# Start of the expert phase: activation-table warm-up and earlier transpose and copy of the second pair's tokens on the tensor, scalar and vector engines

A Trainium2 kernel in raw Bass, reviewed for correctness before it was run.

## The reference

~~~python
import jax, jax.numpy as jnp
from jax import lax
import numpy as np
D_MODEL = 1024
BATCH = 1
SEQ = 512
DEPTH = 1
EXPAND = 2
D_MIX = EXPAND * D_MODEL
HEAD_DIM = 64
D_SSM = D_MIX // 2
D_ATT = D_MIX - D_SSM
H_SSM = D_SSM // HEAD_DIM
H_ATT = D_ATT // HEAD_DIM
SSM_GROUPS = 2
SSM_HPG = H_SSM // SSM_GROUPS
D_STATE = 128
CONV_K = 4
CONV_DIM = D_SSM + 2 * SSM_GROUPS * D_STATE
SSD_CHUNK = 128
DT_MIN = 0.001
DT_MAX = 0.1
ATT_BLOCK = 128
N_EXPERT_GROUPS = 4
EXPERTS_PER_GROUP = 8
N_EXPERTS = N_EXPERT_GROUPS * EXPERTS_PER_GROUP
D_EXPERT = D_MODEL // 4
TOP_K_IN_GROUP = 2
EPS = 1e-6
OFF_Z = 0
OFF_XBC = OFF_Z + D_SSM
OFF_DT = OFF_XBC + CONV_DIM
OFF_Q = OFF_DT + H_SSM
OFF_K = OFF_Q + D_ATT
OFF_V = OFF_K + D_ATT
OFF_F = OFF_V + D_ATT
IN_COLS = OFF_F + H_ATT
kernel_name = "hybrid_ssd_fox_hmoe"
def rmsnorm(x, w):
    xf = x.astype(jnp.float32)
    y = xf * lax.rsqrt(jnp.mean(xf * xf, axis=-1, keepdims=True) + EPS)
    return (y * w.astype(jnp.float32)).astype(x.dtype)
def causal_dwconv(u, w, b):
    out = lax.conv_general_dilated(
        u, w[:, None, :].astype(u.dtype), window_strides=(1,), padding=[(CONV_K - 1, 0)],
        dimension_numbers=('NWC', 'WIO', 'NWC'), feature_group_count=u.shape[-1])
    return out + b.astype(u.dtype)
def ssd_chunked(xs, dt, A, Bm, Cm, d_skip):
    b, s = xs.shape[0], xs.shape[1]
    nc, L = s // SSD_CHUNK, SSD_CHUNK
    G, R, P, N = SSM_GROUPS, SSM_HPG, HEAD_DIM, D_STATE
    X = xs.astype(jnp.float32).reshape(b, nc, L, G, R, P)
    dtc = dt.astype(jnp.float32).reshape(b, nc, L, G, R)
    Bc = Bm.astype(jnp.float32).reshape(b, nc, L, G, N)
    Cc = Cm.astype(jnp.float32).reshape(b, nc, L, G, N)
    a = dtc * A.astype(jnp.float32).reshape(G, R)
    cum = jnp.cumsum(a, axis=2)
    Xdt = X * dtc[..., None]
    cum_t = jnp.moveaxis(cum, 2, -1)
    causal = jnp.tril(jnp.ones((L, L), dtype=bool))
    seg = cum_t[..., :, None] - cum_t[..., None, :]
    decay = jnp.exp(jnp.where(causal, seg, -jnp.inf))
    CB = jnp.einsum('bclgn,bcsgn->bcgls', Cc, Bc)
    y_diag = jnp.einsum('bcgls,bcgrls,bcsgrp->bclgrp', CB, decay, Xdt)
    decay_to_end = jnp.exp(cum[:, :, -1:] - cum)
    states = jnp.einsum('bclgn,bclgr,bclgrp->bcgrpn', Bc, decay_to_end, Xdt)
    chunk_decay = jnp.exp(cum[:, :, -1])
    def step(h, inp):
        dec, st = inp
        return dec[..., None, None] * h + st, h
    h0 = jnp.zeros((b, G, R, P, N), jnp.float32)
    _, h_in = lax.scan(step, h0, (jnp.moveaxis(chunk_decay, 1, 0), jnp.moveaxis(states, 1, 0)))
    h_in = jnp.moveaxis(h_in, 0, 1)
    y_off = jnp.einsum('bclgn,bcgrpn,bclgr->bclgrp', Cc, h_in, jnp.exp(cum))
    y = y_diag + y_off + X * d_skip.astype(jnp.float32).reshape(G, R)[:, :, None]
    return y.reshape(b, s, G * R * P).astype(xs.dtype)
def forgetting_attention(q, k, v, log_f):
    b, s, h, d = q.shape
    nb = s // ATT_BLOCK
    scale = 1.0 / np.sqrt(d).astype(np.float32)
    qt = jnp.transpose(q, (0, 2, 1, 3))
    kt = jnp.transpose(k, (0, 2, 1, 3))
    vt = jnp.transpose(v, (0, 2, 1, 3))
    c = jnp.transpose(jnp.cumsum(log_f, axis=1), (0, 2, 1))
    qb = jnp.moveaxis(qt.reshape(b, h, nb, ATT_BLOCK, d), 2, 0)
    cqb = jnp.moveaxis(c.reshape(b, h, nb, ATT_BLOCK), 2, 0)
    k_pos = jnp.arange(s)
    def one_block(args):
        qi, cq, blk = args
        q_pos = blk * ATT_BLOCK + jnp.arange(ATT_BLOCK)
        logits = jnp.einsum('bhqd,bhkd->bhqk', qi, kt).astype(jnp.float32) * scale
        logits = logits + cq[..., :, None] - c[:, :, None, :]
        logits = jnp.where(k_pos[None, :] <= q_pos[:, None], logits, -jnp.inf)
        p = jax.nn.softmax(logits, axis=-1)
        return jnp.einsum('bhqk,bhkd->bhqd', p.astype(vt.dtype), vt)
    out = lax.map(one_block, (qb, cqb, jnp.arange(nb)))
    out = jnp.moveaxis(out, 0, 2).reshape(b, h, s, d)
    return jnp.transpose(out, (0, 2, 1, 3)).reshape(b, s, h * d)
def hierarchical_moe(x, w_rg, b_rg, w_re, b_re, w_gate, w_up, w_down):
    xf = x.astype(jnp.float32)
    grp_logits = xf @ w_rg.astype(jnp.float32) + b_rg.astype(jnp.float32)
    grp_prob = jax.nn.softmax(grp_logits, axis=-1)
    g_star = jnp.argmax(grp_logits, axis=-1)
    p_g = jnp.take_along_axis(grp_prob, g_star[..., None], axis=-1)
    exp_logits = (xf @ w_re.astype(jnp.float32) + b_re.astype(jnp.float32)).reshape(
        x.shape[0], x.shape[1], N_EXPERT_GROUPS, EXPERTS_PER_GROUP)
    sel = jnp.take_along_axis(exp_logits, g_star[..., None, None], axis=2)[..., 0, :]
    top_val, top_idx = lax.top_k(sel, TOP_K_IN_GROUP)
    w2 = jax.nn.softmax(top_val, axis=-1) * p_g
    expert_id = g_star[..., None] * EXPERTS_PER_GROUP + top_idx
    gates = jnp.sum(jax.nn.one_hot(expert_id, N_EXPERTS, dtype=jnp.float32) * w2[..., None],
                    axis=-2).astype(x.dtype)
    def per_seq(args):
        xi, gi = args
        hid = jax.nn.silu(jnp.einsum('sd,edf->sef', xi, w_gate)) * jnp.einsum('sd,edf->sef', xi, w_up)
        return jnp.einsum('sef,se,efd->sd', hid, gi, w_down)
    return lax.map(per_seq, (x, gates))
def setup_inputs(seed: int = 0) -> dict:
    key = jax.random.key(seed)
    ks = jax.random.split(key, 24)
    f32 = jnp.float32
    nrm = lambda k, shp, sc: (jax.random.normal(k, shp, f32) * sc).astype(f32)
    gain = lambda k, shp: 1.0 + 0.05 * jax.random.normal(k, shp, f32)
    dt0 = jnp.exp(jax.random.uniform(ks[5], (DEPTH, H_SSM), f32, np.log(DT_MIN), np.log(DT_MAX)))
    return {
        "x": jax.random.normal(ks[0], (BATCH, SEQ, D_MODEL), f32),
        "norm_mix_w": gain(ks[1], (DEPTH, D_MODEL)),
        "w_in": nrm(ks[2], (DEPTH, D_MODEL, IN_COLS), D_MODEL ** -0.5),
        "conv_w": nrm(ks[3], (DEPTH, CONV_K, CONV_DIM), CONV_K ** -0.5),
        "conv_b": nrm(ks[4], (DEPTH, CONV_DIM), 0.01),
        "dt_bias": dt0 + jnp.log(-jnp.expm1(-dt0)),
        "a_log": jnp.log(jax.random.uniform(ks[6], (DEPTH, H_SSM), f32, 1.0, 16.0)),
        "d_skip": gain(ks[7], (DEPTH, H_SSM)),
        "ssm_norm_w": gain(ks[8], (DEPTH, D_SSM)),
        "q_norm_w": gain(ks[9], (DEPTH, HEAD_DIM)),
        "k_norm_w": gain(ks[10], (DEPTH, HEAD_DIM)),
        "fox_f_bias": 3.0 + 0.5 * jax.random.normal(ks[11], (DEPTH, H_ATT), f32),
        "att_out_norm_w": gain(ks[12], (DEPTH, D_ATT)),
        "w_out": nrm(ks[13], (DEPTH, D_MIX, D_MODEL), D_MIX ** -0.5),
        "norm_ffn_w": gain(ks[14], (DEPTH, D_MODEL)),
        "w_router_group": nrm(ks[15], (DEPTH, D_MODEL, N_EXPERT_GROUPS), D_MODEL ** -0.5),
        "b_router_group": nrm(ks[16], (DEPTH, N_EXPERT_GROUPS), 0.01),
        "w_router_expert": nrm(ks[17], (DEPTH, D_MODEL, N_EXPERTS), D_MODEL ** -0.5),
        "b_router_expert": nrm(ks[18], (DEPTH, N_EXPERTS), 0.01),
        "w_expert_gate": nrm(ks[19], (DEPTH, N_EXPERTS, D_MODEL, D_EXPERT), D_MODEL ** -0.5),
        "w_expert_up": nrm(ks[20], (DEPTH, N_EXPERTS, D_MODEL, D_EXPERT), D_MODEL ** -0.5),
        "w_expert_down": nrm(ks[21], (DEPTH, N_EXPERTS, D_EXPERT, D_MODEL), D_EXPERT ** -0.5),
    }
def reference(x, norm_mix_w, w_in, conv_w, conv_b, dt_bias, a_log, d_skip, ssm_norm_w,
              q_norm_w, k_norm_w, fox_f_bias, att_out_norm_w, w_out, norm_ffn_w,
              w_router_group, b_router_group, w_router_expert, b_router_expert,
              w_expert_gate, w_expert_up, w_expert_down):
    b, s = x.shape[0], x.shape[1]
    for l in range(DEPTH):
        h = rmsnorm(x, norm_mix_w[l])
        proj = h @ w_in[l]
        z = proj[..., OFF_Z:OFF_XBC]
        xbc = jax.nn.silu(causal_dwconv(proj[..., OFF_XBC:OFF_DT], conv_w[l], conv_b[l]))
        xs = xbc[..., :D_SSM]
        Bm = xbc[..., D_SSM:D_SSM + SSM_GROUPS * D_STATE]
        Cm = xbc[..., D_SSM + SSM_GROUPS * D_STATE:]
        dt = jax.nn.softplus(proj[..., OFF_DT:OFF_Q].astype(jnp.float32) + dt_bias[l].astype(jnp.float32))
        A = -jnp.exp(a_log[l].astype(jnp.float32))
        y_ssm = ssd_chunked(xs, dt, A, Bm, Cm, d_skip[l])
        y_ssm = rmsnorm(y_ssm * jax.nn.silu(z), ssm_norm_w[l])
        q = rmsnorm(proj[..., OFF_Q:OFF_K].reshape(b, s, H_ATT, HEAD_DIM), q_norm_w[l])
        k = rmsnorm(proj[..., OFF_K:OFF_V].reshape(b, s, H_ATT, HEAD_DIM), k_norm_w[l])
        v = proj[..., OFF_V:OFF_F].reshape(b, s, H_ATT, HEAD_DIM)
        log_f = jax.nn.log_sigmoid(proj[..., OFF_F:].astype(jnp.float32) + fox_f_bias[l].astype(jnp.float32))
        y_att = rmsnorm(forgetting_attention(q, k, v, log_f), att_out_norm_w[l])
        x = x + jnp.concatenate([y_ssm, y_att], axis=-1) @ w_out[l]
        x = x + hierarchical_moe(rmsnorm(x, norm_ffn_w[l]), w_router_group[l], b_router_group[l],
                                 w_router_expert[l], b_router_expert[l], w_expert_gate[l],
                                 w_expert_up[l], w_expert_down[l])
    return x
_drawn_inputs = setup_inputs
def setup_inputs(seed=0):
    import zlib
    import numpy as np
    out = dict(_drawn_inputs(seed))
    spreads = {}
    factors = {'conv_b': 4.764, 'b_router_group': 7.827, 'b_router_expert': 6.448}
    for name, (base, spread) in spreads.items():
        noise = np.random.default_rng([zlib.crc32(name.encode()), seed]).standard_normal(out[name].shape)
        drawn = base * np.exp(spread * noise) if base else spread * noise
        out[name] = __import__('jax').numpy.asarray(drawn.astype(out[name].dtype))
    for name, factor in factors.items():
        out[name] = (out[name] * factor).astype(out[name].dtype)
    return out
~~~

## The kernel before

This version passed the check below.

Parts that the change does not touch are left out, as marked.

~~~python
from contextlib import ExitStack
import concourse.bass as bass
from concourse import mybir
ALU = mybir.AluOpType
ACT = mybir.ActivationFunctionType
AX = mybir.AxisListType.X
F32 = mybir.dt.float32
F32R = mybir.dt.float32r
BF16 = mybir.dt.bfloat16
I32 = mybir.dt.int32
P = 128
D = 1024
T = 512
TC = T // P
KC = D // P
H = 16
HD = 64
DS = 1024
CONV_K = 4
OFF_Z, OFF_XBC = 0, DS
OFF_DT = OFF_XBC + DS + 512
OFF_Q = OFF_DT + H
OFF_K = OFF_Q + DS
OFF_V = OFF_K + DS
OFF_F = OFF_V + DS
NG, NEG = 4, 8
NE = NG * NEG
DE = 256
EPS = 1e-6
MASKED = -1e30
CAP = 64
NPAIR = NE // 2
ROUNDS = T // CAP
NGU, NDN = 3, 4
AHEAD = 12
SWEPT = 2
NO_ROW = 4 * T
BLK = 512
RAW = 6
HL = 10
LOW_BY_DVE, LOW_BY_BOTH = 5 * 8 + HL, 11 * 8 + HL
BLOCKS = ([("z", 0), ("z", 1), ("xbc", 0), ("xbc", 1), ("xbc", 2), ("q", 0), ("q", 1), ("k", 0), ("k", 1),
           ("v", 0), ("v", 1), ("so", 0), ("so", 1), ("ao", 0), ("ao", 1)])
NSLOT = len(BLOCKS) * KC
N_Z, N_XBC, N_QK, N_V, N_SO, N_AO, N_END = 0, 8, 20, 36, 44, 52, 60
SSD_OUT = {3: (0, 1), 4: (2, 3), 5: (4, 5), 6: (6, 7)}
NFEAT = 12
NTR = 10
T_X, T_QK, T_SY, T_P, T_END = 8, 18, 34, 42, 106
NU = TC * H
NHP = H // 2
NSTEP = NU // 2
# ... lines 53 to 55 left out
CV_MIX, CV_SSM, CV_ATT, CV_TAP, CV_CB, CV_Q, CV_K, CV_FFN, CV_N = 0, 8, 16, 24, 72, 84, 85, 86, 94
def hybrid_layer(nc, x, norm_mix_w, w_in, conv_w, conv_b, dt_bias, a_log, d_skip, ssm_norm_w, q_norm_w, k_norm_w,
# ... lines 58 to 60 left out
    x2_dram = nc.dram_tensor("x2_rows", [T, D], F32).ap()
    slots_dram = nc.dram_tensor("slots", [T * NE, 4], I32).ap()
    slots_by_pos = slots_dram.rearrange("(s e) w -> s (e w)", e=NE)
    with ExitStack() as ctx:
        uid = [0]
        def sb(name, shape, dt=F32, where=ctx):
            return where.enter_context(nc.sbuf_tensor("s_" + name, shape, dt))
# ... lines 68 to 76 left out
        def sem(name):
            if name not in sems:
                sems[name] = ctx.enter_context(nc.semaphore(name))
# ... lines 80 to 99 left out
        m.update(overlay("region_t", 14,
# ... lines 101 to 108 left out
                         [("pad_r", [P, 5, T], F32), ("per_token", [P, 11, TC], F32), ("goh", [P, TC, NG], F32), ("gex", [P, TC, NG], F32),
                          ("desc", [P, NE], F32), ("E12", [P, 2, TC, NE], F32), ("t12", [P, 2, TC, NE], F32), ("occ", [P, TC, NE], F32)],
                         [("sg", [P, DE], F32), ("hid", [P, DE], F32), ("hidT", [P, 2, DE], F32), ("yrow", [P, 2, D], F32),
                          ("slot_rows", [P, NPAIR], I32), ("slot_scale", [P, 2, NPAIR], F32), ("slot", [P, 4, 4], I32)],
                         ))
# ... lines 114 to 139 left out
        x2T, pick, vals = m["x2T"], m["pick"], m["vals"]
        inv, gi, gm, zg, pg, m1, i1, m2, i2, e2, e21 = (m["per_token"][:, i, :] for i in range(11))
        goh, gex, desc = m["goh"], m["gex"], m["desc"]
        eid = sb("eid", [P, 2, TC])
# ... lines 144 to 151 left out
        ps = [ctx.enter_context(nc.psum_tensor(f"bank{i}", [P, 512], F32)) for i in range(8)]
# ... lines 153 to 160 left out
        V = X
# ... lines 162 to 195 left out
        def low_engine(what, i):
            if what == "w" and LOW_BY_DVE <= i < LOW_BY_BOTH:
                return "dve"
            return "dve" if i % 2 else "pool"
# ... lines 200 to 218 left out
        def slot_after(n, k):
            b, j = divmod(n, 4)
            i = b * KC + k + HL
            return [i] if j == 3 and i < NSLOT else []
        def unit(v):
            step, par = divmod(v, 2)
# ... lines 225 to 272 left out
        def load_gate_up(sp, p, b, wrap=False, parts=(0, 1, 2, 3)):
            e = p % NPAIR if wrap else p
            for half in range(2):
                for which, w in ((0, w_expert_gate), (1, w_expert_up)):
                    if 2 * half + which not in parts:
                        continue
                    src = w[0][bass.ds(e + half * NPAIR, 1)].rearrange("e (p k) f -> p (e k f)", p=P)
                    sp.dma_start(m[f"gu{b}"][:, half, which, :, :].rearrange("p k f -> p (k f)"), src).then_inc(sem(f"gu_in{b}"), 16)
        def load_last_gate_up(sp):
            p = NPAIR - 1
            for part in range(2):
                rows = slice(part * KC // 2, (part + 1) * KC // 2)
                for half in range(2):
                    for which, w in ((0, w_expert_gate), (1, w_expert_up)):
                        src = w[0][p + half * NPAIR].rearrange("(p k) f -> p k f", p=P)[:, rows, :]
                        sp.dma_start(m[f"gu{p % NGU}"][:, half, which, rows, :], src).then_inc(sem(f"gu_last{part}"), 16)
        def load_down(sp, p, b, wrap=False):
            e = p % NPAIR if wrap else p
# ... lines 291 to 419 left out
        def _(pool):
# ... lines 421 to 514 left out
            for n in range(N_SO, N_AO):
                for k in range(KC):
                    for s in attention_steps(n, k):
                        if s and s % TC == 0:
                            sum_squares(s // TC - 1)
                    for i in slot_after(n, k):
                        if low_engine("w", i) == "pool":
                            weight_low(pool, i)
                    if n == N_AO - 1 and k == 0:
                        sum_squares(NHP - 1)
            lows(KC * 13 + HL, NSLOT)
# ... lines 526 to 611 left out
        def _(act):
# ... lines 613 to 655 left out
            for n in range(N_Z, N_XBC):
                i = n - N_Z
                act.wait_ge(sem("pass_done"), n + 1)
                if i == 0:
                    act.wait_ge(sem("x_rstd"), 1)
                act.activation(zs[:, i % 4, (i // 4) * BLK:(i // 4 + 1) * BLK], pass_bank(n)[:], ACT.Silu, scale=rx[:, i % 4:i % 4 + 1])\
                    .then_inc(sem("z_silu"), 1)
                if i == 1:
# ... lines 664 to 674 left out
            def silu_x(f):
# ... lines 676 to 680 left out
                else:
                    dst = BC[:, f - 8, :]
                act.activation(dst, acc[:, f % 2, :], ACT.Silu).then_inc(sem("x_silu"), 1)
            for n in range(N_XBC, N_QK):
                f = n - N_XBC
# ... lines 686 to 769 left out
                    low_made(act, "yT", KC - 2)
                    low_made(act, "yT", KC - 1)
                act.activation(ysq[:], ps[7][:], ACT.Square).then_inc(sem("ay_squared"), 1)
            for i in range(8):
                n = N_V + i
                act.wait_ge(sem("pass_done"), n + 1)
                if i == 0:
                    act.wait_ge(sem("diag_done"), 4 * TC)
                    act.wait_ge(sem("y_skip"), TC)
                act.activation(V[:, i % 4, (i // 4) * BLK:(i // 4 + 1) * BLK], ps[n % 2][:], ACT.Copy).then_inc(sem("v_copied"), 1)
                for k in SSD_OUT.get(i, ()):
                    y_high(k)
                highs_after(n)
                if 2 <= i < 6:
                    y_square(i - 2)
                if i == 5:
                    rstd(yss[:], yln[:], rs_s[:], "y", DS)
                    act.wait_ge(sem("slots_cleared"), 16)
                    p_exp(0)
                    p_exp(1)
            for n in range(N_SO, N_AO):
                for k in range(KC):
                    for i in slot_after(n, k):
                        high(i)
                    for s in attention_steps(n, k):
                        if s + 1 < NSTEP:
                            p_exp(2 * s + 2)
                        pt_store(2 * s)
                        if s + 1 < NSTEP:
                            p_exp(2 * s + 3)
                        if s and s % TC == 0:
                            heads_out(s // TC - 1)
                    if n == N_AO - 1 and k == 0:
                        heads_out(NHP - 1)
            load_gate_up(act, 0, 0)
            load_down(act, 0, 0)
            for n in range(N_AO, N_AO + 4):
                act.wait_ge(sem("pass_done"), n + 1)
                if n == N_AO:
                    act.wait_ge(sem("ay_sums"), 1)
                    rstd(ps[4][:, 0:TC], aln[:], rs_a[:], "ya", DS)
                highs_after(n)
            def x2T_store(c):
                act.wait_ge(sem("x2_transposed"), 2 * c + 1)
                if c >= 2:
                    act.wait_ge(sem("logits_done"), c - 1)
                act.activation(x2T[:, c % 2, 0:4, :].rearrange("p k t -> p (k t)"), chunk_banks(c)[0][:], ACT.Copy)\
                    .then_inc(sem("x2T_front"), 1)
            for c in range(TC):
                act.wait_ge(sem("residual_added"), 12 + c + 1)
                if c == TC - 1:
                    x2T_store(c)
                act.activation(square_sink(c), zs[:, c, :], ACT.Square, accum_out=fss[:, c:c + 1]).then_inc(sem("f_squared"), 1)
                act.wait_ge(sem("f_squared"), c + 1)
                rstd(fss[:, c:c + 1], fln[:, c:c + 1], rf[:, c:c + 1], "f", D)
                if c < TC - 1:
                    x2T_store(c)
            act.wait_ge(sem("router_exponents"), 1)
            act.activation(gex[:], gex[:], ACT.Exp).then_inc(sem("router_exps"), 1)
            act.wait_ge(sem("router_exponents"), 2)
            act.activation(e2, e2, ACT.Exp).then_inc(sem("router_exps"), 1)
            def tokens_copy(p, j):
                act.wait_ge(sem("xg_transposed"), p + 1)
                if not isinstance(p, int) or p >= 2:
                    act.wait_ge(sem("gate_up_done"), p - 1)
                for k in range(4):
                    last = act.activation(m["xgT"][:, j, k, :], ps[2][:, k * P:(k + 1) * P], ACT.Copy, scale=wpk[:, k:k + 1])
                last.then_inc(sem("xgT_act"), 1)
            def gate(p, j, rms):
                act.wait_ge(sem("gate_up_done"), p + 1)
                if not isinstance(p, int) or p >= 1:
                    act.wait_ge(sem("hid_done"), p)
                act.activation(m["sg"][:], ps[j][:, 0:DE], ACT.Silu, scale=rms).then_inc(sem("gate_silu"), 1)
            def rows_scale(p, j, gates):
                act.wait_ge(sem("down_done"), p + 1)
                if not isinstance(p, int) or p >= 2:
                    act.wait_ge(sem(f"rows_out{j}"), (p - j) * 8)
                act.activation(m["yrow"][:, j, 0:BLK], ps[6][:], ACT.Copy, scale=gates).then_inc(sem("y_scaled_act"), 1)
            def expert_more(p, r4):
                tokens_copy(p, r4 % 2)
                gate(p, r4 % 2, slot[:, r4, 3:4].bitcast(F32))
                rows_scale(p, r4 % 2, slot[:, r4, 2:3].bitcast(F32))
            tokens_copy(0, 0)
            act.wait_ge(sem("scales_in_slots"), 1)
            gate(0, 0, slot_scale[:, 1, 0:1])
            tokens_copy(1, 1)
            for p in range(NPAIR):
                if p < AHEAD:
                    gate(p + 1, (p + 1) % 2, slot_scale[:, 1, p + 1:p + 2])
                if p < NPAIR - 2:
                    tokens_copy(p + 2, p % 2)
                rows_scale(p, p % 2, slot_scale[:, 0, p:p + 1])
                if AHEAD <= p < NPAIR - 1:
                    gate(p + 1, (p + 1) % 2, slot_scale[:, 1, p + 1:p + 2])
            more_experts(act, expert_more)
        @block.tensor
        def _(pe):
            pe.wait_ge(sem("const_ident"), 1)
            pe.wait_ge(sem("vec_in"), 16)
            pe.transpose(ps[7][:, 0:KC], vecs[0:KC, :], ident[0:KC, 0:KC]).then_inc(sem("cvec_done"), 1)
            def chunk_transpose(c):
                pe.wait_ge(sem(f"x_in{c}"), 16)
                if c >= 2:
                    pe.wait_ge(sem("xT_low"), 2 * c - 2)
                for k in range(KC):
                    last = pe.transpose(chunk_banks(c)[k // 4][:, k % 4 * P:(k % 4 + 1) * P], xin[:, c, k * P:(k + 1) * P], ident[:])
                    if k % 4 == 3:
                        last.then_inc(sem("x_turned"), 1)
            def rstd_rows():
                pe.wait_ge(sem("const_ones"), 1)
                for c in range(TC):
                    pe.wait_ge(sem("rstd_diag"), c + 1)
                    last = pe.matmul(ps[4][:, c * P:(c + 1) * P], ones[:], m["sq"][:, c * P:(c + 1) * P], start=True, stop=True)
                last.then_inc(sem("rstd_rows"), 1)
            def step_sums():
                pe.wait_ge(sem("wdtf_in"), 16 * 2)
                for k in range(KC):
                    pe.wait_ge(sem("hT_scaled"), k + 1)
                    for half in range(2):
                        last = pe.matmul(ps[5][half * HD:half * HD + 32, 0:T // 2], wdtf[:, k, :],
                                         hTf[:, k, half * T // 2:(half + 1) * T // 2], start=(k == 0), stop=(k == KC - 1))
                last.then_inc(sem("dtf_done"), 1)
            def vectors_transpose():
                pe.wait_ge(sem("vec_in"), 16 * 10)
                pe.transpose(ps[4][:, 0:CV_N], vecs[:], ident[0:CV_N, 0:CV_N]).then_inc(sem("cvec_done"), 1)
            def three(dst, ah, al, bh, bl, start, stop):
                pe.matmul(dst, ah, bh, start=start, stop=False)
                pe.matmul(dst, ah, bl, start=False, stop=False)
                return pe.matmul(dst, al, bh, start=False, stop=stop)
            def pass_tile(n, k):
                b, j = divmod(n, 4)
                kind = BLOCKS[b][0]
                i = b * KC + k
                if n >= 3 and k == 0:
                    pass_read(pe, n - 4 if n == 4 else n - 2)
                hi, lo = {"ao": (ayTh, ayTl), "so": (m["syTh"], m["syTl"]), "z": (xTh, xTl)}.get(kind, (hTh, hTl))
                if b == 0 and k % (KC // 2) == 0:
                    pe.wait_ge(sem("xT_low"), 2 * j + 2 * k // KC + 1)
                if j == 0:
                    low_made(pe, "w", i)
                    if kind == "so":
                        low_made(pe, "yT", k)
                    elif kind == "ao":
                        pe.wait_ge(sem("ay_low"), k + 1)
                    elif n == N_XBC:
                        pe.wait_ge(sem("hT_low"), k + 1)
                s = i % HL
# ... lines 917 to 958 left out
            for n in range(N_QK):
                for k in range(KC):
                    pass_tile(n, k)
                    if n == 1 and k == KC // 2 - 1:
                        chunk_transpose(3)
                    if n == 2 and k == KC // 2 - 1:
                        rstd_rows()
                if n == 0:
# ... lines 967 to 1036 left out
            for i in range(17):
# ... lines 1038 to 1056 left out
                if step == 1:
# ... lines 1058 to 1060 left out
                    diag(c, 3)
                if step == 2 and c < TC - 1:
                    state(c, 0)
                    state(c, 1)
                if step == 3 and c < TC - 1:
                    cb(c + 1)
                    seg(c + 1, 0)
# ... lines 1068 to 1096 left out
            def pv(step):
# ... lines 1098 to 1101 left out
                pt_stored(pe, 2 * step + 1)
                if hp and qb == 0:
                    pe.wait_ge(sem("ay_low"), hp)
                for kb in range(qb + 1):
# ... lines 1106 to 1117 left out
            for n in range(N_SO, N_AO):
                for k in range(KC):
                    pass_tile(n, k)
                    for s in attention_steps(n, k):
# ... lines 1122 to 1124 left out
                        if s:
                            pv(s - 1)
                    if n == N_AO - 1 and k == 0:
                        pv(NSTEP - 1)
            def x2_transpose(c):
# ... lines 1130 to 1156 left out
            def slot_tokens(c):
                pe.wait_ge(sem("picked"), c + 1)
                for k in range(2):
                    for half in range(2):
                        last = pe.matmul(ps[5][half * CAP:(half + 1) * CAP, 0:NPAIR], pick_tok(c)[:, k, :],
                                         E12[:, k, c, half * NPAIR:(half + 1) * NPAIR], start=(c == 0 and k == 0), stop=(c == TC - 1 and k == 1))
                return last
            for n in range(N_AO, N_END):
                c = n - N_END + TC - 1
                for k in range(KC):
                    pass_tile(n, k)
                    if c >= 0 and k == 1:
                        x2_transpose(c)
                    if c >= 0 and k == 5:
                        if c == 0:
                            pe.wait_ge(sem("wr_scaled"), 1)
                        router(c)
                    if c == 2 and k == 6:
                        ranks(1)
                if c == 1:
                    ranks(0)
                if n == N_AO:
                    pe.wait_ge(sem("ay_summed"), NHP)
                    for c in range(TC):
                        last = pe.matmul(ps[4][:, c:c + 1], ysum[:, c * P:(c + 1) * P], ones[:, 0:1], start=True, stop=True)
                    last.then_inc(sem("ay_sums"), 1)
            x2_transpose(TC - 1)
            router(TC - 1)
            last_rank_from(0)
            last_rank_from(1)
            ranks(2)
            last_rank_from(2)
            slot_tokens(0)
            slot_tokens(1)
            ranks(3)
            slot_tokens(2)
            slot_tokens(3).then_inc(sem("slots_done"), 1)
            for c in range(TC):
                last = pe.matmul(ps[6][:, 2 * NE:3 * NE], ones[:], occ[:, c, :], start=(c == 0), stop=(c == TC - 1))
            last.then_inc(sem("ranks_done"), 1)
            pe.wait_ge(sem("vals_dve"), 1)
            pe.wait_ge(sem("vals_pool"), 1)
            for i in range(2 * TC):
                for half in range(2):
                    last = pe.matmul(ps[0][half * CAP:(half + 1) * CAP, 0:2 * NPAIR].rearrange("p (w e) -> p w e", w=2), pick[:, i, :],
                                     vals[:, i, :, half * NPAIR:(half + 1) * NPAIR], start=(i == 0), stop=(i == 2 * TC - 1))
            last.then_inc(sem("slots_done"), 1)
            def tokens_transpose(p, j):
                pe.wait_ge(sem(f"xg_in{j}"), (p - j) * 8 + 16)
                if not isinstance(p, int) or p >= 1:
                    pe.wait_ge(sem("xgT_act"), p)
                    pe.wait_ge(sem("xgT_dve"), p)
                rows = m["xg"][:, j, :].rearrange("t (p k) -> t k p", k=KC)
                for k in range(KC):
                    last = pe.transpose(ps[2 + k // 4][:, (k % 4) * P:(k % 4 + 1) * P], rows[:, k, :], ident[:])
                last.then_inc(sem("xg_transposed"), 1)
            def gate_up(p, r4):
                j = r4 % 2
                pe.wait_ge(sem("xgT_act"), p + 1)
                pe.wait_ge(sem("xgT_dve"), p + 1)
                if not isinstance(p, int) or p >= 2:
                    pe.wait_ge(sem("hid_done"), p - 1)
                gu = gate_up_in(pe, p, r4)
                if isinstance(p, int) and p < SWEPT:
                    for which in range(2):
                        cols = slice(which * DE, (which + 1) * DE)
                        for k in range(KC):
                            for half in range(2):
                                r = slice(half * CAP, (half + 1) * CAP)
                                last = pe.matmul(ps[j][r, cols], m["xgT"][:, j, k, r], gu[:, half, which, k, :],
                                                 start=(which == 0 and k == 0), stop=(k == KC - 1), skip_group_check=True)
                        last.then_inc(sem("gate_up_done" if which else "gate_swept"), 1)
                    return
                for k in range(KC):
                    if isinstance(p, int) and p == NPAIR - 1 and k % (KC // 2) == 0:
                        pe.wait_ge(sem(f"gu_last{2 * k // KC}"), 64)
                    for half in range(2):
                        r = slice(half * CAP, (half + 1) * CAP)
                        last = pe.matmul(ps[j][r, :].rearrange("p (w f) -> p w f", w=2), m["xgT"][:, j, k, r],
                                         gu[:, half, :, k, :], start=(k == 0), stop=(k == KC - 1))
                last.then_inc(sem("gate_up_done"), 1)
            def hid_transpose(p):
                pe.wait_ge(sem("hid_done"), p + 1)
                if not isinstance(p, int) or p >= 1:
                    pe.wait_ge(sem("hidT_stored"), p)
                for q in range(2):
                    last = pe.transpose(ps[4][:, q * P:(q + 1) * P], m["hid"][:].rearrange("t (p q) -> t q p", q=2)[:, q, :], ident[:])
                last.then_inc(sem("hid_transposed"), 1)
            def down(p, r4):
                j = r4 % 2
                pe.wait_ge(sem("hidT_stored"), p + 1)
                dn = down_in(pe, p, r4)
                if not isinstance(p, int) or p >= 1:
                    pe.wait_ge(sem("y_scaled_act"), p)
                    pe.wait_ge(sem("y_scaled_dve"), p)
                for nb in range(2):
                    for q in range(2):
                        for half in range(2):
                            r = slice(half * CAP, (half + 1) * CAP)
                            at = q * P + half * CAP
                            last = pe.matmul(ps[6 + nb][r, :], m["hidT"][:, j, at:at + CAP], dn[:, half, q, nb * BLK:(nb + 1) * BLK],
                                             start=(q == 0), stop=(q == 1))
                last.then_inc(sem("down_done"), 1)
            def expert_more(p, r4):
                tokens_transpose(p, r4 % 2)
                gate_up(p, r4)
                hid_transpose(p)
                down(p, r4)
            tokens_transpose(0, 0)
            gate_up(0, 0)
            tokens_transpose(1, 1)
            for p in range(NPAIR):
                if p < AHEAD:
                    gate_up(p + 1, p + 1)
                hid_transpose(p)
                if p < NPAIR - 2:
                    tokens_transpose(p + 2, p % 2)
                down(p, p)
                if AHEAD <= p < NPAIR - 1:
                    gate_up(p + 1, p + 1)
            more_experts(pe, expert_more)
        @block.vector
        def _(dve):
            count = [0]
            def step():
                count[0] += 1
                return count[0]
            dve.memset(eps[:], EPS).then_inc(sem("eps_set"), 1)
            dve.wait_ge(sem("eps_set"), 1)
            dve.memset(up[:, :, 0:3], 0.0).then_inc(sem("dve_seq"), 1)
            dve.wait_ge(sem("dve_seq"), step())
            def lows_after(n):
                for i in slots_after(n):
                    if low_engine("w", i) == "dve":
                        weight_low(dve, i)
            def chunk_mix(c):
                for half in range(2):
                    k, t = chunk_cols(c, half)
                    dve.wait_ge(sem("x_turned"), 2 * c + half + 1)
                    dve.tensor_tensor(hTf[:, k, t], chunk_banks(c)[half][:].rearrange("p (k t) -> p k t", t=P),
                                      over(cvec[:, CV_MIX + half * KC // 2:CV_MIX + (half + 1) * KC // 2], P, KC // 2, P), ALU.mult)\
                        .then_inc(sem("x_mixed"), 1)
            dve.wait_ge(sem("cvec_done"), 1)
            dve.tensor_copy(cvec[:, 0:KC], ps[7][:, 0:KC]).then_inc(sem("dve_seq"), 1)
            dve.wait_ge(sem("dve_seq"), step())
            def chunk_low(c):
                for half in range(2):
                    dve.wait_ge(sem("xT_high"), 2 * c + half + 1)
                    for r in range(KC // 2):
                        k, t = half * KC // 2 + r, slice(c * P, (c + 1) * P)
                        last = dve.scalar_tensor_tensor(out=xTl[:, k, t], in0=chunk_banks(c)[half][:, r * P:(r + 1) * P],
                                                        scalar=cvec[:, CV_MIX + k:CV_MIX + k + 1], in1=xTh[:, k, t].bitcast(F32),
                                                        op0=ALU.mult, op1=ALU.subtract)
                    last.then_inc(sem("xT_low"), 1)
            def normalise(first, end):
                for k in range(first, end):
                    dve.tensor_tensor(hTf[:, k, :], hTf[:, k, :], ps[4][:], ALU.mult).then_inc(sem("hT_scaled"), 1)
            chunk_mix(0)
            weight_low(dve, 1)
            chunk_low(0)
            weight_low(dve, 3)
            weight_low(dve, 5)
            chunk_mix(1)
            weight_low(dve, 7)
            chunk_low(1)
            for c in (2, 3):
                chunk_mix(c)
                chunk_low(c)
            dve.wait_ge(sem("x_rstd"), 1)
            for c in range(TC):
                dve.tensor_scalar(m["sq"][:, c * P:(c + 1) * P], ident[:], rx[:, c:c + 1], None, ALU.mult).then_inc(sem("rstd_diag"), 1)
            weight_low(dve, 9)
# ... lines 1329 to 1491 left out
            for i in range(16):
# ... lines 1493 to 1502 left out
                if i % 4 == 2:
                    y_add(c, 1)
                if i % 4 == 3 and c < TC - 1:
                    state_keep(c, 0)
                    state_keep(c, 1)
# ... lines 1508 to 1545 left out
            for n in range(N_V, N_SO):
                if n == N_V + 6:
                    p_scale(0)
                for k in SSD_OUT.get(n - N_V, ()):
                    yT_scale(k)
                    if k % 2 == 0 and k:
                        output_low(dve, k - 1)
                if n == N_V + 5:
# ... lines 1554 to 1558 left out
            for n in range(N_SO, N_AO):
                for k in range(KC):
# ... lines 1561 to 1563 left out
                    for s in attention_steps(n, k):
# ... lines 1565 to 1568 left out
                        if s + 1 < NSTEP:
                            p_scale(s + 1)
                        if s and s % TC == 0:
                            heads_low(s // TC - 1)
                    if n == N_AO - 1 and k == 0:
                        heads_low(NHP - 1)
                if n == N_SO:
# ... lines 1576 to 1650 left out
            route_second(3)
            places(2)
            pick_tokens(2)
            places(3)
            pick_tokens(3)
            dve.tensor_tensor(gex[:], lg[:, :, 0:NG], over(gm, P, TC, NG), ALU.subtract).then_inc(sem("router_exponents"), 1)
            dve.tensor_tensor(e2, m2, m1, ALU.subtract).then_inc(sem("router_exponents"), 1)
            done(dve.tensor_tensor(pick[:], iota[:].unsqueeze(1).broadcast_to([P, 2 * TC, CAP]),
                                   over(place[:].rearrange("p k c -> p (k c)"), P, 2 * TC, CAP), ALU.is_equal))
            dve.wait_ge(sem("slots_done"), 1)
            dve.tensor_scalar(slot_rows[:], ps[5][:, 0:NPAIR], float(NO_ROW), None, ALU.add).then_inc(sem("rows_known"), 1)
            for k, at in ((0, i1), (1, i2)):
                dve.tensor_scalar(eid[:, k, :], at, -1.0, float(NE), ALU.mult, ALU.add).then_inc(sem("dve_seq"), 1)
                step()
            dve.wait_ge(sem("router_exps"), 2)
            done(dve.tensor_reduce(zg, gex[:], AX, ALU.add))
            done(dve.reciprocal(pg, zg))
            done(dve.tensor_scalar(e21, e2, 1.0, None, ALU.add))
            done(dve.reciprocal(inv, e21))
            gates = pay[:, :, :, 2].bitcast(F32)
            done(dve.tensor_tensor(gates[:, 0, :], inv, pg, ALU.mult))
            done(dve.tensor_tensor(gates[:, 1, :], e2, gates[:, 0, :], ALU.mult))
            dve.tensor_tensor(vals[:, :, 0, :], E12[:].rearrange("p k c e -> p (k c) e"), over(gates.rearrange("p k c -> p (k c)"), P, 2 * TC, NE),
                              ALU.mult).then_inc(sem("vals_dve"), 1)
            dve.wait_ge(sem("slots_done"), 2)
            dve.tensor_copy(slot_scale[:].rearrange("p w e -> p (w e)"), ps[0][:, 0:2 * NPAIR]).then_inc(sem("scales_in_slots"), 1)
            dve.scalar_tensor_tensor(out=dest_i[:], in0=place[:], scalar=float(NE), in1=eid[:], op0=ALU.mult, op1=ALU.add)\
                .then_inc(sem("payload_ready"), 1)
            dve.wait_ge(sem("ranks_done"), TC + 1)
            dve.tensor_reduce(most[:], ps[6][:, 2 * NE:3 * NE], AX, ALU.max).then_inc(sem("dve_seq"), 1)
            dve.wait_ge(sem("dve_seq"), step())
            dve.tensor_copy(most_i[:], most[:]).then_inc(sem("most_known"), 1)
            dve.wait_ge(sem("scales_in_slots"), 1)
            def tokens_copy(p, j):
                dve.wait_ge(sem("xg_transposed"), p + 1)
                if not isinstance(p, int) or p >= 2:
                    dve.wait_ge(sem("gate_up_done"), p - 1)
                dve.tensor_tensor(m["xgT"][:, j, 4:8, :], ps[3][:].rearrange("p (k t) -> p k t", k=4), over(wpk[:, 4:8], P, 4, P), ALU.mult)\
                    .then_inc(sem("xgT_dve"), 1)
            def gated(p, j, rms):
                dve.wait_ge(sem("gate_silu"), p + 1)
                if not isinstance(p, int) or p >= 1:
                    dve.wait_ge(sem("hid_transposed"), p)
                dve.scalar_tensor_tensor(out=m["hid"][:], in0=ps[j][:, DE:], scalar=rms, in1=m["sg"][:], op0=ALU.mult, op1=ALU.mult)\
                    .then_inc(sem("hid_done"), 1)
            def hidT_store(p, j):
                dve.wait_ge(sem("hid_transposed"), p + 1)
                if not isinstance(p, int) or p >= 2:
                    dve.wait_ge(sem("down_done"), p - 1)
                dve.tensor_copy(m["hidT"][:, j, :], ps[4][:, 0:DE]).then_inc(sem("hidT_stored"), 1)
            def rows_scale(p, j, gates):
                dve.wait_ge(sem("down_done"), p + 1)
                if not isinstance(p, int) or p >= 2:
                    dve.wait_ge(sem(f"rows_out{j}"), (p - j) * 8)
                dve.tensor_scalar(m["yrow"][:, j, BLK:], ps[7][:], gates, None, ALU.mult).then_inc(sem("y_scaled_dve"), 1)
            def expert_more(p, r4):
                tokens_copy(p, r4 % 2)
                gated(p, r4 % 2, slot[:, r4, 3:4].bitcast(F32))
                hidT_store(p, r4 % 2)
                rows_scale(p, r4 % 2, slot[:, r4, 2:3].bitcast(F32))
            tokens_copy(0, 0)
            gated(0, 0, slot_scale[:, 1, 0:1])
            tokens_copy(1, 1)
            for p in range(NPAIR):
                hidT_store(p, p % 2)
                if p < AHEAD:
                    gated(p + 1, (p + 1) % 2, slot_scale[:, 1, p + 1:p + 2])
                if p < NPAIR - 2:
                    tokens_copy(p + 2, p % 2)
                rows_scale(p, p % 2, slot_scale[:, 0, p:p + 1])
                if AHEAD <= p < NPAIR - 1:
                    gated(p + 1, (p + 1) % 2, slot_scale[:, 1, p + 1:p + 2])
            more_experts(dve, expert_more)
_INS = ["x", "norm_mix_w", "w_in", "conv_w", "conv_b", "dt_bias", "a_log", "d_skip", "ssm_norm_w", "q_norm_w", "k_norm_w",
        "fox_f_bias", "att_out_norm_w", "w_out", "norm_ffn_w", "w_router_group", "b_router_group", "w_router_expert",
        "b_router_expert", "w_expert_gate", "w_expert_up", "w_expert_down"]
def kernel(**inputs):
    import numpy as _np
    import concourse.bacc as _bacc
    from concourse import mybir as _mybir
    from concourse.bass_utils import run_bass_kernel_spmd as _run
    nc = _bacc.Bacc("TRN2", target_bir_lowering=False, num_devices=1)
    arrays, args = {}, []
    for name in _INS:
        a = _np.ascontiguousarray(inputs[name])
        arrays[f"in_{name}_dram"] = a
        args.append(nc.dram_tensor(f"in_{name}_dram", a.shape, _mybir.dt.from_np(a.dtype), kind="ExternalInput").ap())
    args.append(nc.dram_tensor("out_0_dram", (1, T, D), _mybir.dt.float32, kind="ExternalOutput").ap())
    hybrid_layer(nc, *args)
    r = _run(nc, [arrays], core_ids=[0])
    return r.results[0]["out_0_dram"]
~~~

## The change

The change shortens the start of the expert loop. A one-element Silu right after the router's exponentials brings in the Silu table while ScalarE would otherwise wait, so the first real gate does not pay for the switch. The tensor engine transposes the second pair's tokens between the gate sweep and the up sweep of pair 0. ScalarE and VectorE copy those tokens out before they handle pair 0's gate, so that `gate_up(1, 1)` finds its operand ready.

~~~diff
--- before.py
+++ after.py
@@ -827,8 +827,9 @@
             act.wait_ge(sem("router_exponents"), 1)
             act.activation(gex[:], gex[:], ACT.Exp).then_inc(sem("router_exps"), 1)
             act.wait_ge(sem("router_exponents"), 2)
             act.activation(e2, e2, ACT.Exp).then_inc(sem("router_exps"), 1)
+            act.activation(m["sg"][0:1, 0:1], e2[0:1, 0:1], ACT.Silu)
             def tokens_copy(p, j):
                 act.wait_ge(sem("xg_transposed"), p + 1)
                 if not isinstance(p, int) or p >= 2:
                     act.wait_ge(sem("gate_up_done"), p - 1)
@@ -849,11 +850,11 @@
                 tokens_copy(p, r4 % 2)
                 gate(p, r4 % 2, slot[:, r4, 3:4].bitcast(F32))
                 rows_scale(p, r4 % 2, slot[:, r4, 2:3].bitcast(F32))
             tokens_copy(0, 0)
+            tokens_copy(1, 1)
             act.wait_ge(sem("scales_in_slots"), 1)
             gate(0, 0, slot_scale[:, 1, 0:1])
-            tokens_copy(1, 1)
             for p in range(NPAIR):
                 if p < AHEAD:
                     gate(p + 1, (p + 1) % 2, slot_scale[:, 1, p + 1:p + 2])
                 if p < NPAIR - 2:
@@ -1225,8 +1226,10 @@
                                 r = slice(half * CAP, (half + 1) * CAP)
                                 last = pe.matmul(ps[j][r, cols], m["xgT"][:, j, k, r], gu[:, half, which, k, :],
                                                  start=(which == 0 and k == 0), stop=(k == KC - 1), skip_group_check=True)
                         last.then_inc(sem("gate_up_done" if which else "gate_swept"), 1)
+                        if p == 0 and which == 0:
+                            tokens_transpose(1, 1)
                     return
                 for k in range(KC):
                     if isinstance(p, int) and p == NPAIR - 1 and k % (KC // 2) == 0:
                         pe.wait_ge(sem(f"gu_last{2 * k // KC}"), 64)
@@ -1263,9 +1266,8 @@
                 hid_transpose(p)
                 down(p, r4)
             tokens_transpose(0, 0)
             gate_up(0, 0)
-            tokens_transpose(1, 1)
             for p in range(NPAIR):
                 if p < AHEAD:
                     gate_up(p + 1, p + 1)
                 hid_transpose(p)
@@ -1708,10 +1710,10 @@
                 gated(p, r4 % 2, slot[:, r4, 3:4].bitcast(F32))
                 hidT_store(p, r4 % 2)
                 rows_scale(p, r4 % 2, slot[:, r4, 2:3].bitcast(F32))
             tokens_copy(0, 0)
+            tokens_copy(1, 1)
             gated(0, 0, slot_scale[:, 1, 0:1])
-            tokens_copy(1, 1)
             for p in range(NPAIR):
                 hidT_store(p, p % 2)
                 if p < AHEAD:
                     gated(p + 1, (p + 1) % 2, slot_scale[:, 1, p + 1:p + 2])
~~~

## The check

The check is the build for the chip, then a run in the instruction-level simulator with its race detector on. The run must end, and the outputs must be finite and agree with the reference within bounds. The ways it can end:

A. it passes
B. a data race: two accesses to the same memory (SBUF, PSUM or DRAM) that nothing orders, a PSUM bank conflict among them
C. a semaphore race: a wait that different increments can meet, or an increment or clear that is not ordered with a wait and can change what the wait sees
D. deadlock or hang: instructions wait on each other for ever, whether the build finds the cycle, the simulator stops, or the run times out
E. NaN or inf turns up in an output or on the way
F. wrong values: finite, but they differ from the reference by more than the check allows
G. a read of memory that was never written or still holds another tile's data, or an access out of bounds
H. the build refuses the kernel: no space, an operand or instruction that the hardware rules do not allow, or a check of the builder such as low-precision accumulation
I. the chip stops the program with an error

## The review, before the run

**New Silu on ScalarE (least trusted).**
- The added line is `act.activation(m["sg"][0:1, 0:1], e2[0:1, 0:1], ACT.Silu)`. The instruction before it is `act.activation(e2, e2, ACT.Exp).then_inc(sem("router_exps"), 1)`, so the Silu reads a word the Exp has just written.
- The only wait in front of the pair is `act.wait_ge(sem("router_exponents"), 2)`, which orders VectorE's subtraction before the Exp. Nothing on ScalarE waits for `router_exps` to reach 2 before the Silu. VectorE's wait on it does not hold ScalarE back.
- Program order on one engine is not completion. The Trainium skill's VectorE page reports stale same-engine reads without a semaphore, and includes a ScalarE accumulator used by the next op.
- The rest of the visible kernel obeys this rule. ScalarE does `act.wait_ge(sem("f_squared"), c + 1)` on its own increment before `rstd`. VectorE wraps dependent steps in `done(...)`, and waits for its own `scales_in_slots` before using `slot_scale`. No visible unguarded same-engine read-after-write appears in the version that passed.
- The value is thrown away, so a stale read of `e2` cannot by itself make the numbers wrong. A detector looks at the access, not its use.

**The Silu's write to `sg`.**
- `sg` is first in the last visible list of `region_t`, under `pad_r` of the routing list. `pad_r` is 10240 bytes and `sg` is 1024, so `per_token` and the tensors behind it in the routing list (from 10240 on) are not hit.
- The older tensors on that word are declared in omitted lines. By then ScalarE has waited for `ay_sums`, `residual_added` and `router_exponents`, which covers the users that come before those increments.
- The later `gate(0, ...)` write to `sg` is ordered: ScalarE's `xgT_act` increment comes later in its FIFO, PE waits for it, and ScalarE waits for `gate_up_done`.
- `e2`'s bytes are reused by `yrow` only after `down_done`, far downstream of ScalarE.

**PE order and deadlock.**
- `tokens_transpose(0, 0)` makes `xg_transposed` 1, and both copies make `xgT_act` and `xgT_dve` 1.
- `gate_up(0, 0)` runs the gate sweep and increments `gate_swept`. It then calls `tokens_transpose(1, 1)`, which needs `xg_in1` at (1-1)*8+16 = 16 and both copy semaphores at 1. They are already 1.
- `xg_transposed` becomes 2 and the up sweep follows.
- ScalarE and VectorE wait for 2 in `tokens_copy(1, 1)`. With p = 1 there is no `gate_up_done` wait, so no cycle arises.
- `gate(0)` then waits for `gate_up_done` 1, which PE reaches without it.
- The pair 1 gather is in omitted code. It has its own `xg` slot, so a dependence on `gate_up_done` is unlikely.
- The call runs once: `p == 0 and which == 0` sits inside the `isinstance(p, int) and p < SWEPT` branch, and the old call is removed.

**PSUM.**
- The transposes write `ps[2]` and `ps[3]`, while the split sweep accumulates in `ps[0]`. The bank's bits were cleared at `which == 0 and k == 0`. Transposes in other banks leave them alone, so the up columns still overwrite first and then add.
- Pair 0's readers of `ps[2]` and `ps[3]` finish before the new transposes through the two copy semaphores.
- `ps[0]` is read only after `gate_up_done`.

**Buffers.**
- `xgT[:, 1]` is filled while PE reads `xgT[:, 0]`; these are distinct slots.
- `tokens_copy(2, 0)` still waits for `gate_up_done` 1.
- `hid`, `hidT` and `yrow` keep their waits and counts.

**Counts, shapes, numerics.**
- Each moved call still runs once per engine, so the totals of `xg_transposed`, `xgT_act`, `xgT_dve` and `gate_silu` are unchanged.
- The warm-up has matching [1, 1] operands. Its input is exp(m2 - m1), at most 1, so it is finite. It carries no increment.

The reordering holds up. The unguarded read of `e2` does not.

Chances: A 22%, B 70%, C 1%, D 3%, E 0.5%, F 1%, G 1%, H 1%, I 0.5%.

Forecast: B

## The result

The version failed with a data race.

~~~text
RaceCondition: Single-core race (core 0)
READ(s_per_token) without proper synchronization with prior op WRITE(s_per_token) which is Activation instruction #473, but this READ is only synchronized with Activation instructions through #471.
Prior Instruction I-2302 : ACT Activation wait:S[router_exponents]>=2 out=[dt.float32@s_per_token_set+36:[[44, 128], [1, 4]]] in=[dt.float32@s_per_token_set+36:[[44, 128], [1, 4]], 0, 1, 0] func=ActivationFunctionType.Exp  update:S[router_exps]++1
Current Instruction I-2303 : ACT Activation out=[dt.float32@s_sg_set:[[256, 1], [1, 1]]] in=[dt.float32@s_per_token_set+36:[[44, 1], [1, 1]], 0, 1, 0] func=ActivationFunctionType.Silu 
~~~

## The repair

A later version passed the same check. Against the failing version:

~~~diff
--- before.py
+++ after.py
@@ -822,19 +822,19 @@
                 act.activation(square_sink(c), zs[:, c, :], ACT.Square, accum_out=fss[:, c:c + 1]).then_inc(sem("f_squared"), 1)
                 act.wait_ge(sem("f_squared"), c + 1)
                 rstd(fss[:, c:c + 1], fln[:, c:c + 1], rf[:, c:c + 1], "f", D)
                 if c < TC - 1:
                     x2T_store(c)
             act.wait_ge(sem("router_exponents"), 1)
             act.activation(gex[:], gex[:], ACT.Exp).then_inc(sem("router_exps"), 1)
             act.wait_ge(sem("router_exponents"), 2)
             act.activation(e2, e2, ACT.Exp).then_inc(sem("router_exps"), 1)
-            act.activation(m["sg"][0:1, 0:1], e2[0:1, 0:1], ACT.Silu)
+            act.activation(ssq[0:1, 0:1], ident[0:1, 0:1], ACT.Silu)
             def tokens_copy(p, j):
                 act.wait_ge(sem("xg_transposed"), p + 1)
                 if not isinstance(p, int) or p >= 2:
                     act.wait_ge(sem("gate_up_done"), p - 1)
                 for k in range(4):
                     last = act.activation(m["xgT"][:, j, k, :], ps[2][:, k * P:(k + 1) * P], ACT.Copy, scale=wpk[:, k:k + 1])
                 last.then_inc(sem("xgT_act"), 1)
             def gate(p, j, rms):
                 act.wait_ge(sem("gate_up_done"), p + 1)
~~~

## Why

**The fault.** The added line `act.activation(m["sg"][0:1, 0:1], e2[0:1, 0:1], ACT.Silu)` follows `act.activation(e2, e2, ACT.Exp).then_inc(sem("router_exps"), 1)` on ScalarE. The Silu reads one word that the Exp writes, and no wait stands between them.

**The operands in the message.** `per_token` has shape `[P, 11, TC]` with `TC` = 4, so a row is 44 elements. `e2` is index 9 of the eleven slices, so it starts at element 9 × 4 = 36. The prior instruction writes `s_per_token_set+36` with pattern `[[44, 128], [1, 4]]`, which is all of `e2`. The current one reads `s_per_token_set+36` with `[[44, 1], [1, 1]]`, which is `e2[0:1, 0:1]`. The functions printed are Exp and Silu, so the pair is these two lines and no others.

**The missing order.** The Exp carries `wait:S[router_exponents]>=2`. That wait orders VectorE's subtraction before the Exp and says nothing about when the Exp completes. The Exp raises `router_exps`, and the visible code waits for 2 on that semaphore on VectorE (`dve.wait_ge(sem("router_exps"), 2)`), not on ScalarE. The printed Silu has no wait at all.

The detector therefore finds the read covered only through Activation instruction #471, while the writer is #473. Being next in the same instruction stream does not count as order. The data flow is real, so this is a read-after-write that nothing orders.

**The repair.** One line changes: `act.activation(ssq[0:1, 0:1], ident[0:1, 0:1], ACT.Silu)`.

- The new input is what removes the reported race. `ident` is a constant prepared long before, and PE already uses it in the first transposes after `const_ident`. The Silu no longer reads anything the Exp writes.
- This is a cure and not a silencing, because the dependence itself is gone. The value was never used, so any settled, finite input serves the warm-up.
- The new output, `ssq` in place of `sg`, is not needed for the reported conflict. The message accuses a read of `s_per_token` only.
- The repair leaves the moved `tokens_transpose(1, 1)` and both moved `tokens_copy(1, 1)` calls as they were, and that version passed. The reordering has nothing to do with the fault.

Another cure for the reported read would keep the line and put `act.wait_ge(sem("router_exps"), 2)` in front of it; it leaves the write to `sg` as it was. The two Exps raise that semaphore to 2, so this wait covers the write of `e2`. Not run.

**What stays open.** The run stopped at the first conflict. Whether the Silu's write to `sg`, which lies in an overlaid region, would have been accepted with only the input changed is not run. For `ident` a chain of waits is visible: PE waits for `const_ident`, later raises `ay_sums`, and ScalarE waits for `ay_sums` before the Silu. The write of `ident` with its increment, and the earlier users of `ssq`, are in omitted lines. That these are in order rests on the passing run. Nothing shown says whether the warm-up saves time.

## On a chip

The unordered read would very probably leave the outputs unharmed: a stale `e2` word would be the finite difference m2 - m1, and the Silu's one-element result is overwritten by the first `gate` before VectorE uses `sg`, as the code shows. Whether the write to `sg` would meet another user of that region lies in omitted lines. The kind of hazard, a same-engine read with no wait, is real, since the Trainium skill's page "VectorE: DVE Perf Modes" reports stale same-engine reads on trn2 without a semaphore, including a ScalarE accumulator output used as the next op's scale. A ScalarE result read as the next op's stream input, as here, is not measured there.

## The review in hindsight

The review was right in both letter and cause. The deciding step was "Nothing on ScalarE waits for `router_exps` to reach 2 before the Silu", together with the remark that VectorE's wait on that semaphore does not hold ScalarE back. The printed message names the same two instructions and the same missing order.

Two supporting steps held. It compared the new line with the kernel's own habit, `act.wait_ge(sem("f_squared"), c + 1)` before `rstd`, where ScalarE waits on its own increment. It also did not let the discarded result excuse the access: "A detector looks at the access, not its use."

Its clearance of the reordering on PE, ScalarE and VectorE is borne out, because those moves are unchanged in the version that passed. Its clearance of the write to `sg` was not tested: the failing run stopped at the read, and the repair moved that write to `ssq`.

## What to carry to other kernels

Treat a dummy or warm-up instruction as a full instruction: list its reads and writes and find the wait that orders each one, even when its result is thrown away. When an added line reads what the line above it on the same engine has just written, look for a wait on that writer's own semaphore, because program order alone did not satisfy the detector here. Give such an instruction a constant whose write is already ordered before it by a wait as its input, as the repair does with `ident`, and check its output the same way.
